# A change to a kernel

A Trainium2 kernel in raw Bass. Each change is traced through the code before it is run; then its result is given, and at the end why.

## The inputs

From the reference program:

~~~python
D_MODEL = 1024
BATCH = 1
SEQ = 1024
DEPTH = 1
ATTN_HEADS = 8
ATTN_HEAD_DIM = 64
ATTN_V_DIM = 2 * ATTN_HEAD_DIM
ROPE_THETA = 500000.0
ROPE_DIM = ATTN_HEAD_DIM // 4
Q_BLOCK = 128
GMLP_WIDTH = D_MODEL
GMLP_GROUPS = 8
GMLP_GROUP_DIM = GMLP_WIDTH // GMLP_GROUPS
GMLP_CHUNK = 128
PEER_HEADS = 8
PEER_KEYS = 128
PEER_EXPERTS = PEER_KEYS * PEER_KEYS
PEER_TOPK = 16
PEER_QDIM = 256
PEER_HALF = PEER_QDIM // 2
PEER_TOKEN_BLOCK = 128
NORM_EPS = 1e-6
N_MOD = 6
Q_COLS = ATTN_HEADS * 2 * ATTN_HEAD_DIM
K_COLS = ATTN_HEADS * 2 * ATTN_HEAD_DIM
V_COLS = ATTN_HEADS * ATTN_V_DIM
Z_COLS = 2 * GMLP_WIDTH
GATE_COLS = 2 * D_MODEL
IN_COLS = Q_COLS + K_COLS + V_COLS + Z_COLS + GATE_COLS
SPLITS = [Q_COLS, Q_COLS + K_COLS, Q_COLS + K_COLS + V_COLS, Q_COLS + K_COLS + V_COLS + Z_COLS]
kernel_name = "hybrid_diffattn_gmlp_peer_encoder"
~~~

The reference program's inputs, by name, type and shape:

~~~text
x: float32 [1, 1024, 1024]
c: float32 [1, 1024]
positions: int32 [1, 1024]
w_ada: float32 [1, 1024, 6144]
b_ada: float32 [1, 6144]
g_pre_mix: float32 [1, 1024]
g_post_mix: float32 [1, 1024]
w_in: float32 [1, 1024, 7168]
lambda_q1: float32 [1, 64]
lambda_k1: float32 [1, 64]
lambda_q2: float32 [1, 64]
lambda_k2: float32 [1, 64]
g_subln: float32 [1, 128]
w_attn_branch: float32 [1, 1024, 1024]
gmlp_ln_g: float32 [1, 1024]
gmlp_ln_b: float32 [1, 1024]
w_spatial: float32 [1, 8, 128, 128]
b_spatial: float32 [1, 8, 128]
w_gmlp_branch: float32 [1, 1024, 1024]
w_out: float32 [1, 1024, 1024]
g_pre_ffn: float32 [1, 1024]
g_post_ffn: float32 [1, 1024]
w_peer_q: float32 [1, 1024, 2048]
peer_sub_keys: float32 [1, 8, 2, 128, 128]
peer_u: float32 [1, 16384, 1024]
peer_v: float32 [1, 16384, 1024]
~~~

## The kernel

This version passes the check below. Parts that the changes do not touch are left out, as marked.

~~~python
import math
from contextlib import ExitStack
import numpy as np
import concourse.bass as bass
from concourse import mybir
F32 = mybir.dt.float32
F32R = mybir.dt.float32r
F16 = mybir.dt.float16
I32 = mybir.dt.int32
U32 = mybir.dt.uint32
ALU = mybir.AluOpType
ACT = mybir.ActivationFunctionType
AXX = mybir.AxisListType.X
P = 128
T = 1024
D = 1024
KT = D // P
TB = T // P
HALF = 512
# ... lines 20 to 23 left out
KEYS = 128
# ... lines 25 to 32 left out
ND = 4
NG = TB - ND
EARLY_DOTS = 144
Q0, K0, V0, ZU0, ZV0, GA0, GG0 = 0, 8, 16, 24, 32, 40, 48
class Layer:
# ... lines 38 to 53 left out
    def build(self):
        nc = self.nc
        with self.ctx:
# ... lines 57 to 72 left out
            self.route_scr = self.scratch("route_scratch", [KEYS, P, HALF])
            self.h2_scr = self.scratch("token_rows_scratch", [NG, P, D])
# ... lines 75 to 115 left out
    def conditioning(self, x):
# ... lines 117 to 129 left out
        with ExitStack() as s:
# ... lines 131 to 141 left out
            with nc.Block() as block:
# ... lines 143 to 169 left out
                def _(dve):
# ... lines 171 to 187 left out
                    link(dve.tensor_scalar(turns[:], turns[:], magic, None, ALU.subtract))
# ... lines 189 to 191 left out
                    for part in (c1, c2, c3):
                        link(dve.scalar_tensor_tensor(ang[:], turns[:], -part, ang[:], ALU.mult, ALU.add))
# ... lines 194 to 214 left out
                    link(dve.tensor_tensor(self.lam[:], lam2[:, 2:3], lam2[:, 3:4], ALU.subtract))
                    link(dve.tensor_scalar(self.lam[:], self.lam[:], LAMBDA_INIT, None, ALU.add))
    def broadcast_rows(self, pe, to, diag):
        for half in range(2):
            last = pe.matmul(to[half], self.ones_head[:], diag[:, half * HALF:(half + 1) * HALF], start=True, stop=True)
        return last
    def mean_square(self, name, src, rstd, sq, total=None, summed_before=False):
# ... lines 222 to 232 left out
        with ExitStack() as c:
# ... lines 234 to 237 left out
            with nc.Block() as block:
                @block.scalar
                def _(act):
# ... lines 241 to 248 left out
                    act.activation(rstd[:], ps[:, 2:4].rearrange("p b t -> p (b t)"), ACT.Copy).then_inc(copied, 1)
# ... lines 250 to 285 left out
    def rms_modulate(self, name, x, gain, shift, hi, lo, summed_before=False):
# ... lines 287 to 291 left out
        with ExitStack() as s:
# ... lines 293 to 295 left out
            with nc.Block() as block:
                @block.vector
                def _(dve):
# ... lines 299 to 303 left out
                    for k in range(KT):
# ... lines 305 to 307 left out
                        dve.tensor_tensor(lo[:, k], sq[:, k % 2], hi[:, k].bitcast(F32), ALU.subtract).then_inc(lo_done, 1)
                @block.scalar
                def _(act):
                    for k in range(KT):
# ... lines 312 to 314 left out
                        act.activation(hi[:, k], sq[:, k % 2], ACT.Copy).then_inc(hi_done, 1)
    def product3(self, pe, out, w_hi, w_lo, x_hi, x_lo, start, stop):
        pe.matmul(out, w_hi, x_hi, start=start, stop=False)
        pe.matmul(out, w_hi, x_lo, start=False, stop=False)
        return pe.matmul(out, w_lo, x_hi, start=False, stop=stop)
    def projection(self, name, wt, first, x_hi, x_lo, tiles, act_out=None, dve_out=None, pe_after=None, dve_after=None, pool_program=None,
                   segments=None, rows=None):
# ... lines 322 to 330 left out
        with ExitStack() as c:
# ... lines 332 to 335 left out
            per_tile, row_base = rows or (0, 0)
            if rows:
# ... lines 338 to 346 left out
            with nc.Block() as block:
                @block.sync
                def _(sp):
# ... lines 350 to 363 left out
                    if rows:
# ... lines 365 to 367 left out
                def _(act):
                    def split(j, s):
                        act.wait_ge(loaded[s], j * 8 + (16 - 8 * s))
                        act.wait_ge(product, j + 1)
                        act.activation(flat(w_hi, s), raw[:, s], ACT.Copy).then_inc(w_hi_done, 1)
                    def empty(j, s, own):
                        for i in range(per_tile):
# ... lines 375 to 377 left out
                            act.activation(r_out[:, slot], r_ps[slot], ACT.Copy).then_inc(r_copied, 1)
# ... lines 379 to 383 left out
                    for s in range(2):
                        split(s, s)
                    for begin, end, own, _ in segments:
                        with act.Fori(begin // 2, min(end // 2, turns - 1)) as it:
                            for s in range(2):
                                empty(it * 2 + s, s, own)
                                split(it * 2 + (2 + s), s)
# ... lines 391 to 393 left out
                def _(dve):
                    dve.sem_inc(w_split, 2)
                    def split(j, s):
                        dve.wait_ge(w_hi_done, j + 1)
                        dve.tensor_tensor(flat(w_lo, s), raw[:, s], flat(w_hi, s).bitcast(F32), ALU.subtract).then_inc(w_split, 1)
# ... lines 399 to 402 left out
                    for s in range(2):
                        split(s, s)
                    if dve_after is None:
                        for begin, end, _, own in segments:
                            with dve.Fori(begin // 2, min(end // 2, turns - 1)) as it:
                                for s in range(2):
                                    empty(it * 2 + s, s, own)
                                    split(it * 2 + (2 + s), s)
                        for s in range(2):
                            empty(tiles - 2 + s, s, own)
                    else:
                        empty(0, 0, dve_out)
                        split(2, 0)
                        with dve.Fori(0, turns - 2) as it:
                            for s in range(2):
                                empty(it * 2 + (1 + s), 1 - s, dve_out)
                                split(it * 2 + (3 + s), 1 - s)
                                dve_after(dve, it * 2 + s, s)
                        empty(tiles - 3, 1, dve_out)
                        split(tiles - 1, 1)
# ... lines 423 to 429 left out
                def _(pe):
                    pe.sem_inc(product, 2)
                    pe.sem_inc(emptied, 2)
                    if rows:
# ... lines 434 to 437 left out
                    def tile(j, s):
# ... lines 439 to 441 left out
                        for half in range(2):
                            t = slice(half * HALF, (half + 1) * HALF)
                            for k in range(KT):
                                if half * KT + k in rows_at:
                                    turn_rows(j, s, rows_at.index(half * KT + k))
                                last = self.product3(pe, self.psum[:, 2 * s + half], w_hi[:, s, k], w_lo[:, s, k],
# ... lines 448 to 473 left out
    def attention(self, h_hi, h_lo):
# ... lines 475 to 480 left out
        KK, QQ, VV = range(3)
# ... lines 482 to 504 left out
        with ExitStack() as c:
# ... lines 506 to 514 left out
            plain = self.sb(c, "att_plain", [P, 2, HALF])
            swung = self.sb(c, "att_swung", [P, HALF])
            prob = self.sb(c, "att_prob", [P, 2, T])
            amap = self.sb(c, "att_map", [P, 2, T])
            a_hi = self.sb(c, "att_a_hi_t", [P, KT, HALF], F32R)
            a_lo = self.sb(c, "att_a_lo_t", [P, KT, HALF], F32R)
# ... lines 521 to 523 left out
            o = self.sb(c, "att_o", [P, HALF])
            flat = lambda t, s: t[:, s].rearrange("p k n -> p (k n)")
            cols = lambda half: slice(half * HALF, (half + 1) * HALF)
# ... lines 527 to 546 left out
            SPLITS = {0: (QQ, 0), 2: (VV, 0), 4: (KK, 1)}
            with nc.Block() as block:
# ... lines 549 to 558 left out
                def _(act):
                    def split_weights(g, i):
# ... lines 561 to 563 left out
                        act.activation(flat(w_hi, r), raw[:], ACT.Copy).then_inc(w_hi_done, 1)
                    def copy(g, e):
                        act.wait_ge(projected, g.at(6, e + 5))
                        act.wait_ge(x_split, g.at(6, e + 5))
                        act.activation(plain[:, e % 2], job, ACT.Copy).then_inc(copied, 1)
                    def high(g, e):
                        i, half = HALVES[e]
                        if i == VV:
                            act.wait_ge(prepared, g.at(6, e + 1))
                            act.activation(v_hi[:, g.par, cols(half)], job, ACT.Copy).then_inc(x_hi_done, 1)
                        else:
                            act.wait_ge(rope, g.at(12, 3 * e + 3))
                            for m in range(2):
                                own = map_rows[m]
                                if i == KK:
                                    last = act.activation(k_both[own, g.par, m, cols(half)], plain[own, e % 2], ACT.Copy)
                                else:
                                    for rows in map_rows:
                                        last = act.activation(q_twice[rows, g.par, m, cols(half)], plain[own, e % 2], ACT.Copy)
# ... lines 583 to 589 left out
                    def turned_hi(h, b):
# ... lines 591 to 593 left out
                        act.activation(a_hi[:, :, (b % 4) * P:(b % 4 + 1) * P], turned.rearrange("p (k q) -> p k q", q=P),
                                       ACT.Copy).then_inc(a_hi_done, 1)
                    def out(h, half):
                        act.wait_ge(out_summed, h.at(2, half + 2))
                        act.wait_ge(stored[1 - half], h.at(16, 16 + 16 * half))
                        act.activation(o[:], o_acc, ACT.Copy).then_inc(out_copied, 1)
                        act.wait_ge(out_copied, h.at(2, half + 2))
                        act.dma_start(self.o_scr[bass.ds(h.at(1, 0), 1), :, cols(half)].rearrange("o p n -> (o p) n"),
                                      o[:]).then_inc(stored[half], 16)
                    def body(h, g):
                        for b in range(BPH):
# ... lines 605 to 612 left out
                            if g and b in SPLITS:
                                i, after = SPLITS[b]
# ... lines 615 to 638 left out
                def _(dve):
# ... lines 640 to 643 left out
                    def split_weights(g, i):
                        r = g.ring(i)
                        dve.wait_ge(w_hi_done, g.at(3, i + 1))
                        dve.tensor_tensor(flat(w_lo, r), raw[:], flat(w_hi, r).bitcast(F32), ALU.subtract).then_inc(w_split, 1)
                    def swing(g, e):
                        i, half = HALVES[e]
                        dve.wait_ge(prepared, g.at(6, e + 1))
                        dve.scalar_tensor_tensor(swung[:], job, SCALE if i == QQ else 1.0, self.sin[:, cols(half)],
                                                 ALU.mult, ALU.mult).then_inc(rope, 1)
                    def rope_sum(g, e):
                        i, half = HALVES[e]
                        x = plain[:, e % 2]
                        dve.scalar_tensor_tensor(x, x, SCALE if i == QQ else 1.0, self.cos[:, cols(half)],
# ... lines 657 to 659 left out
                    def low(g, e):
                        i, half = HALVES[e]
                        dve.wait_ge(x_hi_done, g.at(6, e + 1))
                        if i == VV:
                            last = dve.tensor_tensor(v_lo[:, g.par, cols(half)], job, v_hi[:, g.par, cols(half)].bitcast(F32), ALU.subtract)
                        else:
                            for m in range(2):
                                own = map_rows[m]
                                high = (k_both if i == KK else q_twice)[own, g.par, m, cols(half)].bitcast(F32)
                                to = k_both[map_rows[1 - m], g.par, m, cols(half)] if i == KK else q_lo[own, g.par, cols(half)]
                                last = dve.tensor_tensor(to, plain[own, e % 2], high, ALU.subtract)
# ... lines 671 to 676 left out
                    def combine(h, b):
# ... lines 678 to 685 left out
                        dve.scalar_tensor_tensor(amap[:, b % 2], prob[:, 0], zr[:, 0:1], prob[:, 1], ALU.mult, ALU.subtract)\
                           .then_inc(mixed, 1)
                    def turned_lo(h, b):
                        dve.wait_ge(a_hi_done, h.at(BPH, b + 1))
                        q = slice((b % 4) * P, (b % 4 + 1) * P)
                        dve.tensor_tensor(a_lo[:, :, q], turned.rearrange("p (k q) -> p k q", q=P),
                                          a_hi[:, :, q].bitcast(F32), ALU.subtract).then_inc(a_split, 1)
                    def body(h, g):
                        for b in range(BPH):
# ... lines 695 to 708 left out
                            if g and b in SPLITS:
                                i, after = SPLITS[b]
# ... lines 711 to 731 left out
                def _(pe):
# ... lines 733 to 739 left out
                    def project(g, e):
# ... lines 741 to 747 left out
                        for k in range(KT):
                            last = self.product3(pe, job, w_hi[:, r, k], w_lo[:, r, k], h_hi[:, k, cols(half)], h_lo[:, k, cols(half)],
# ... lines 750 to 760 left out
                    def scores(h, b):
# ... lines 762 to 764 left out
                        for m in range(2):
                            own = map_rows[m]
                            pe.wait_ge(exped, h.at(2 * BPH, 2 * b + m + 1))
                            for half in range(2):
                                to = ps[:, 2 * m + half]
                                pe.matmul(to, q_twice[:, h.par, m, q], k_both[:, h.par, m, cols(half)], start=True, stop=False)
                                last = pe.matmul(to, q_lo[own, h.par, q], k_both[own, h.par, m, cols(half)], start=False, stop=True)
# ... lines 772 to 778 left out
                    def times_v(h, half):
# ... lines 780 to 782 left out
                        for k in range(TB):
                            v = slice(k * P, (k + 1) * P)
                            last = self.product3(pe, o_acc, v_hi[:, h.par, v], v_lo[:, h.par, v],
# ... lines 786 to 812 left out
    def gmlp_and_gates(self, h_hi, h_lo):
# ... lines 814 to 825 left out
        with ExitStack() as c:
# ... lines 827 to 830 left out
            with ExitStack() as p:
# ... lines 832 to 881 left out
                self.projection("front", a["w_in"], ZU0, h_hi, h_lo, TILES, pool_program=pool_program, rows=(3, 0), segments=[
# ... lines 883 to 893 left out
            with nc.Block() as block:
                @block.tensor
                def _(pe):
                    for half in range(2):
                        last = pe.matmul(ps[:, half], self.ones_mean[:], total[:, half * HALF:(half + 1) * HALF], start=True, stop=True)
                    last.then_inc(mean_done, 1)
                @block.vector
                def _(dve):
                    dve.wait_ge(mean_done, 1)
                    for k in range(KT):
                        dve.tensor_tensor(zv[:, k], zv[:, k], ps[:, 0:2].rearrange("p b t -> p (b t)"), ALU.subtract).then_inc(centred, 1)
# ... lines 905 to 916 left out
    def spatial(self, zv, rstd, w, bias, tables):
# ... lines 918 to 936 left out
        with ExitStack() as c:
# ... lines 938 to 944 left out
            with nc.Block() as block:
# ... lines 946 to 967 left out
                def _(act):
                    act.wait_ge(tables, 32)
                    act.activation(w_hi[:], w[:], ACT.Copy).then_inc(w_hi_done, 1)
# ... lines 971 to 973 left out
                    def high(j, s):
                        act.wait_ge(v_turned, j + 1)
                        act.wait_ge(mixed, j + 1)
                        act.activation(v_hi[:, s], turned[s], ACT.Copy).then_inc(v_hi_done, 1)
# ... lines 978 to 986 left out
                def _(dve):
# ... lines 988 to 990 left out
                    dve.tensor_tensor(w_lo[:], w[:], w_hi[:].bitcast(F32), ALU.subtract).then_inc(w_split, 1)
                    def norm(j, s):
                        dve.tensor_tensor(v[:, s], zv[:, bass.ds(j, 1)].rearrange("p o t -> p (o t)"), rstd[:], ALU.mult).then_inc(normed, 1)
                    def low(j, s):
                        dve.wait_ge(v_hi_done, j + 1)
                        dve.tensor_tensor(v_lo[:, s], turned[s], v_hi[:, s].bitcast(F32), ALU.subtract).then_inc(v_split, 1)
# ... lines 997 to 1014 left out
                def _(pe):
# ... lines 1016 to 1024 left out
                    def mix(j, s):
                        pe.wait_ge(v_split, j + 1)
                        pe.wait_ge(biased, j + 1)
                        for k in range(TB):
                            cols = slice(k * P, (k + 1) * P)
                            wh = w_hi[:, bass.ds(j, 1)].rearrange("q o p -> q (o p)")
                            wl = w_lo[:, bass.ds(j, 1)].rearrange("q o p -> q (o p)")
                            pe.matmul(sv[s][:, cols], v_hi[:, s, cols], wh, start=True, stop=False)
                            pe.matmul(sv[s][:, cols], v_hi[:, s, cols], wl, start=False, stop=False)
                            last = pe.matmul(sv[s][:, cols], v_lo[:, s, cols], wh, start=False, stop=True)
# ... lines 1035 to 1051 left out
    def head_norm(self, o, hi, lo):
# ... lines 1053 to 1064 left out
        with ExitStack() as c:
            sq = self.sb(c, "head_sq", [P, 2, T])
            token = self.sb(c, "head_token", [P, HEADS * TB])
            with nc.Block() as block:
# ... lines 1069 to 1073 left out
                def _(act):
# ... lines 1075 to 1081 left out
                    for h in range(HEADS):
                        act.wait_ge(normed, h + 1)
                        act.activation(hi[:, h], o[:, h], ACT.Copy).then_inc(hi_done, 1)
# ... lines 1085 to 1095 left out
                def _(dve):
# ... lines 1097 to 1107 left out
                    for h in range(HEADS):
# ... lines 1109 to 1115 left out
                        dve.tensor_tensor(lo[:, h], o[:, h], hi[:, h].bitcast(F32), ALU.subtract).then_inc(lo_done, 1)
# ... lines 1117 to 1125 left out
    def attention_branch(self, wide, x_hi, x_lo, sg_hi, sg_lo):
# ... lines 1127 to 1132 left out
        with ExitStack() as c:
            gate = self.sb(c, "attn_gate", [P, 2, T])
            raw = self.sb(c, "attn_sg_raw", [P, 2, T])
            def act_out(act, j, s, acc, emptied):
                act.wait_ge(sg_loaded[s], j * 8 + (16 - 8 * s))
                act.activation(column(sg_hi, j), raw[:, s], ACT.Copy).then_inc(sg_hi_done, 1)
            def dve_out(dve, j, s, acc, emptied):
# ... lines 1140 to 1142 left out
                dve.tensor_tensor(column(sg_lo, j), raw[:, s], column(sg_hi, j).bitcast(F32), ALU.subtract).then_inc(sg_split, 1)
# ... lines 1144 to 1153 left out
    def spatial_branch(self, wide, x_hi, x_lo, m_hi, m_lo):
# ... lines 1155 to 1159 left out
        with ExitStack() as c:
            gate = self.sb(c, "spat_gate", [P, 2, T])
            term = self.sb(c, "spat_term", [P, 2, T])
            def act_out(act, j, s, acc, emptied):
                act.wait_ge(added, j + 1)
                act.activation(column(m_hi, j), column(wide, j), ACT.Copy).then_inc(m_hi_done, 1)
            def dve_out(dve, j, s, acc, emptied):
# ... lines 1167 to 1171 left out
                dve.tensor_tensor(column(m_lo, j), column(wide, j), column(m_hi, j).bitcast(F32), ALU.subtract).then_inc(m_split, 1)
            self.projection("spat", self.a["w_gmlp"], 0, x_hi, x_lo, KT, act_out=act_out, dve_out=dve_out,
                            pool_program=self.load_gates(gate, KT, g_loaded))
    def out_projection(self, wide, m_hi, m_lo, total):
        squared = self.sem("out_squared")
        summed = self.sem("out_summed")
        with ExitStack() as c:
            sq = self.sb(c, "out_sq", [P, 2, T])
            def act_out(act, j, s, acc, emptied):
                act.wait_ge(summed, j + 1)
                act.activation(sq[:, s], acc, ACT.Square).then_inc(squared, 1)
                act.activation(wide[:, bass.ds(j, 1)].rearrange("p o t -> p (o t)"), acc, ACT.Copy).then_inc(emptied, 1)
# ... lines 1184 to 1192 left out
            self.projection("out", self.a["w_out"], 0, m_hi, m_lo, KT, act_out=act_out, dve_out=dve_out, rows=(4, 3 * 4 * KT))
# ... lines 1194 to 1245 left out
    def route(self, h2_hi, h2_lo, lists):
        with ExitStack() as c:
            vals = self.sb(c, "top_vals", [P, TB, SIDES, TOPK])
            idxs = self.sb(c, "top_idxs", [P, TB, SIDES, TOPK], F16)
            self.side_tops(h2_hi, h2_lo, vals, idxs)
            self.stage_end()
            self.token_rows(h2_hi, h2_lo)
            self.stage_end()
            self.up_and_lists(vals, idxs, h2_hi, h2_lo, *lists)
            self.stage_end()
    def token_rows(self, h2_hi, h2_lo):
# ... lines 1257 to 1260 left out
        with ExitStack() as c:
            rows = self.sb(c, "h2_rows", [P, 2, D])
            to = [ps[:, 2 * s:2 * s + 2].rearrange("p b t -> p (b t)") for s in range(2)]
            with nc.Block() as block:
                @block.tensor
                def _(pe):
                    for g in range(NG):
                        if g >= 2:
                            pe.wait_ge(copied, g - 1)
                        tok = slice((ND + g) * P, (ND + g + 1) * P)
                        for k in range(KT):
                            at = to[g % 2][:, k * P:(k + 1) * P]
                            pe.matmul(at, h2_hi[:, k, tok].bitcast(F32), self.ident[:], start=True, stop=False)
                            last = pe.matmul(at, h2_lo[:, k, tok].bitcast(F32), self.ident[:], start=False, stop=True)
                        last.then_inc(turned, 1)
                @block.scalar
                def _(act):
                    for g in range(NG):
# ... lines 1279 to 1281 left out
                        act.activation(rows[:, g % 2], to[g % 2], ACT.Copy).then_inc(copied, 1)
                        act.wait_ge(copied, g + 1)
                        act.dma_start(self.h2_scr[g], rows[:, g % 2]).then_inc(stored[g % 2], 16)
                    for s in range(2):
                        act.wait_ge(stored[s], 16 * (NG // 2))
    def side_tops(self, h2_hi, h2_lo, vals, idxs):
# ... lines 1288 to 1297 left out
        with ExitStack() as c:
# ... lines 1299 to 1301 left out
            with nc.Block() as block:
# ... lines 1303 to 1306 left out
                def _(act):
                    act.wait_ge(keys_loaded, 16)
                    act.activation(k_hi[:], k_raw[:], ACT.Copy).then_inc(keys_hi_done, 1)
                @block.vector
                def _(dve):
                    dve.wait_ge(keys_hi_done, 1)
                    dve.tensor_tensor(k_lo[:], k_raw[:], k_hi[:].bitcast(F32), ALU.subtract).then_inc(keys_split, 1)
# ... lines 1314 to 1319 left out
            def act_out(act, j, s, acc, emptied):
                act.wait_ge(scored, j + 1)
                act.activation(q_hi[:, s], acc, ACT.Copy).then_inc(q_hi_done, 1)
            def dve_out(dve, j, s, acc, emptied):
                dve.wait_ge(q_hi_done, j + 1)
                dve.tensor_tensor(q_lo[:, s], acc, q_hi[:, s].bitcast(F32), ALU.subtract).then_inc(emptied, 1)
# ... lines 1326 to 1368 left out
            self.projection("rq", a["w_peer"], 0, h2_hi, h2_lo, SIDES, act_out=act_out, dve_out=dve_out,
                            pe_after=pe_after, dve_after=top)
    def up_and_lists(self, vals, idxs, h2_hi, h2_lo, expert_at, expert_of, weight_of, dots):
        nc, a, ps = self.nc, self.a, self.psum
        SEL = HEADS * TOPK
        GROUP, QUAD = 8, 4
        PIECES = 8
        GROUPS = P // GROUP
        QUADS = P // QUAD
        PER_BLOCK = 20
        AHEAD = 6
        UNITS = KT * (PER_BLOCK - AHEAD) // GROUPS
        C = KEYS
        LATE = ND * PER_BLOCK
# ... lines 1383 to 1388 left out
        onehots = self.sem("sc_onehots")
# ... lines 1390 to 1396 left out
        u_hi_done = self.sem("sc_u_hi")
        u_split = self.sem("sc_u_split")
        hidden = self.sem("sc_hidden")
        gelu_done = self.sem("sc_gelu")
        h_stored = [self.sem(f"sc_h_stored{s}") for s in range(2)]
        hid = [ps[:, s] for s in range(2)]
        U_RING = 4
        TAIL = C - LATE
        PER_CHUNK = EARLY_DOTS // TAIL
        EXP_AT, CHOSEN_AT, TURN_AT, LIST_AT = 4, 9, 11, 14
# ... lines 1407 to 1414 stand in the diff
            best = self.sb(c, "sc_best", [P, HEADS, TOPK])
            pos = self.sb(c, "sc_pos", [P, HEADS, TOPK], U32)
            pos_i = self.sb(c, "sc_pos_i", [P, 2, SEL], U32)
            pos_h = self.sb(c, "sc_pos_h", [P, 2, SEL], F16)
            norm = self.sb(c, "sc_norm", [P, 2, HEADS])
            picks = self.sb(c, "sc_picks", [P, 3, SEL])
            scaled = self.sb(c, "sc_scaled", [SEL, P])
            key_pair = self.sb(c, "sc_key_pair", [SEL, 2, P])
            weight_h = self.sb(c, "sc_weight_h", [SEL, P], F16)
            parts = self.sb(c, "sc_weight_parts", [SEL, 2, P])
# ... lines 1425 to 1431 left out
            u_raw = self.sb(c, "sc_u_raw", [P, 2, D])
            gelu = self.sb(c, "sc_gelu_t", [P, 2, HALF])
            rows = [w[:].rearrange("k s g n -> k (s g n)").bitcast(F32) for w in (away, second)]
            flat_cand = (cand[:].rearrange("p h a b -> p (h a b)"), cand2[:].rearrange("p h c -> p (h c)"))
            u_rows = [flat_cand[r // 2][:, r % 2 * D:(r % 2 + 1) * D] for r in range(U_RING)]
            with nc.Block() as block:
                @block.sync
                def _(sp):
                    dst = self.route_scr.rearrange("i j (b t) -> b j i t", t=P)
                    def load(j):
                        if j >= C:
                            return
                        if j >= 2:
                            sp.wait_ge(u_split, j - 1)
                        sp.dma_start(u_raw[:, j % 2], a["peer_uT"][j]).then_inc(u_loaded[j % 2], 16)
# ... lines 1447 to 1465 stand in the diff
                        sp.wait_ge(h_stored[s], 16 * (C // 2))
                @block.gpsimd
                def _(pool):
                    pool.iota(iota16[:], [[1, TOPK]], base=0, channel_multiplier=0, allow_small_or_imprecise_dtypes=True).then_inc(iotas, 1)
                    pool.iota(key_of[:], [[1, KEYS]], base=0, channel_multiplier=0, allow_small_or_imprecise_dtypes=True).then_inc(iotas, 1)
                    every_u = self.u_rows.rearrange("i j d -> (i j) d")
                    def fetch_u(n):
                        r = n % U_RING
                        if n >= U_RING:
                            pool.wait_ge(dotted, n - U_RING + 1)
# ... lines 1476 to 1489 stand in the diff
                    def do(ins):
                        n[0] += 1
                        ins.then_inc(chain, 1)
                    def all_so_far():
                        if n[0]:
                            dve.wait_ge(chain, n[0])
                    def routing(n, part):
                        b = n // 2 if n % 2 == 0 else ND + n // 2
                        g = b - ND
# ... lines 1499 to 1518 left out
                        if part == 0:
# ... lines 1520 to 1523 left out
                        elif part == 1:
                            for h in range(HEADS):
                                do(dve.match_replace(cand2[:, h], best[:, h, 0:8], cflat[h], LOWEST))
                        elif part == 2:
                            for h in range(HEADS):
                                do(dve.max_index(pos[:, h, 0:8], best[:, h, 0:8], cflat[h]))
                        elif part == 3:
# ... lines 1531 to 1535 left out
                            dve.tensor_tensor(weight, best[:], best[:, :, 0:1].to_broadcast([P, HEADS, TOPK]), ALU.subtract).then_inc(exp_in, 1)
                        elif part == 4:
                            for h in range(HEADS):
                                do(dve.max_index(pos[:, h, 8:16], best[:, h, 8:16], cand2[:, h]))
                        elif part == 5:
# ... lines 1541 to 1547 left out
                        elif part == 6:
                            picked(0)
                        elif part == 7:
                            matches(1)
                        elif part == 8:
                            picked(1)
                        elif part == 9:
# ... lines 1555 to 1566 left out
                        elif part == 10:
                            dve.wait_ge(chosen, n + 1)
                            do(dve.tensor_copy(expert_at[:, g], picks[:, 0]))
                        elif part == LIST_AT:
                            dve.wait_ge(turned, n + 1)
                            dve.tensor_copy(expert_of[:, g], ps[:, 2 + g % 2, 0:P]).then_inc(listed, 1)
                    def tables(b):
# ... lines 1574 to 1580 left out
                        do(dve.tensor_tensor(parts[:, 1], scaled[:], weight_h[:], ALU.subtract))
                        all_so_far()
                        dve.wait_ge(keys_ready, b + 1)
                        for q in range(GROUPS):
                            s = q % 2
                            if b or q >= 2:
                                dve.wait_ge(onehots, b * GROUPS + q - 1)
# ... lines 1588 to 1593 left out
                            dve.wait_ge(distances, b * GROUPS + q + 1)
                            dve.tensor_scalar(second[:, s].rearrange("k g n -> k (g n)"), away[:, s].rearrange("k g n -> k (g n)"),
                                              0.0, None, ALU.is_equal).then_inc(onehots, 1)
                            routing(2 * b + 1, q)
                        dve.wait_ge(onehots, (b + 1) * GROUPS)
                    def dot(n):
                        r, g = n % U_RING, n // P
                        if n % P == 0:
                            dve.wait_ge(rows_loaded[g], 16)
                        dve.wait_ge(u_got[r], 16 * (n // U_RING + 1))
                        dve.tensor_tensor_reduce(out=u_rows[r], in0=u_rows[r], in1=rows[g], scale=1.0, scalar=0.0,
                                                 op0=ALU.mult, op1=ALU.add, accum_out=dots[:, g, n % P:n % P + 1]).then_inc(dotted, 1)
                    dve.wait_ge(iotas, 2)
                    for b in range(ND):
                        for part in range(CHOSEN_AT + 1):
                            routing(2 * b, part)
                        tables(b)
                    dve.wait_ge(listed, NG)
                    for n in range(EARLY_DOTS):
                        dot(n)
                    dve.wait_ge(dotted, EARLY_DOTS)
                @block.scalar
                def _(act):
# ... lines 1617 to 1623 stand in the diff
                        if j >= 2:
                            act.wait_ge(h_stored[s], 16 * (j // 2))
# ... lines 1626 to 1635 stand in the diff
                        act.activation(weight, weight, ACT.Exp).then_inc(exp_out, 1)
                    def apart(b, q):
                        s = q % 2
                        if b or q >= 2:
                            act.wait_ge(onehots, b * GROUPS + q - 1)
                        for i in range(GROUP):
                            t = q * GROUP + i
                            last = act.activation(away[:, s, i], key_of[:], ACT.Abs, bias=key_pair[:, 1, t:t + 1], scale=-1.0)
                        last.then_inc(distances, 1)
                    for b in range(ND):
                        j = b * PER_BLOCK
# ... lines 1647 to 1654 left out
                        if b:
                            act.wait_ge(stored, 16 * PIECES * b)
                        made = AHEAD
                        for q in range(GROUPS):
                            for quad in (2 * q, 2 * q + 1):
                                act.wait_ge(matrices, b * QUADS + quad + 1)
                                act.activation(stage[:, :, quad * QUAD:(quad + 1) * QUAD].rearrange("j i t -> j t i"),
                                               ps[:, 4 + quad % 4].rearrange("j (t i) -> j t i", i=KEYS), ACT.Copy).then_inc(staged, 1)
                            if q + 2 < GROUPS:
                                apart(b, q + 2)
                            if q == EXP_AT:
                                exponentials(2 * b + 1)
                            if UNITS * (q + 1) >= KT * (made + 1 - AHEAD):
                                chunk(j + made)
                                made += 1
                        assert made == PER_BLOCK
                    for j in range(LATE, C):
                        chunk(j)
# ... lines 1673 to 1685 stand in the diff
                    for b in range(ND):
                        for i in range(AHEAD):
                            for k in range(KT):
                                piece(b * PER_BLOCK + i, k)
                        pe.wait_ge(chosen, 2 * b + 1)
                        if b:
                            pe.wait_ge(staged, b * QUADS)
                        for i in range(3):
                            last = pe.transpose(ps[:, 4, i * P:(i + 1) * P], picks[:, i], self.ident[:])
                        last.then_inc(turned, 1)
                        for q in range(GROUPS):
                            for unit in range(UNITS * q, UNITS * (q + 1)):
                                piece(b * PER_BLOCK + AHEAD + unit // KT, unit % KT)
                            pe.wait_ge(onehots, b * GROUPS + q + 1)
# ... lines 1700 to 1717 left out
                    for j in range(LATE, C):
                        for k in range(KT):
                            piece(j, k)
    def experts(self, y, expert_at, expert_of, weight_of, dots):
        nc, a, ps = self.nc, self.a, self.psum
        C = KEYS
        SEG = C // NG
        DOTS = P // SEG
        DOT_CHUNKS = (NG * P - EARLY_DOTS) // DOTS
# ... lines 1727 to 1731 left out
        rows_loaded = [self.sem(f"ex_rows_loaded{i}") for i in range(2)]
# ... lines 1733 to 1751 left out
        with ExitStack() as c:
# ... lines 1753 to 1755 left out
            g = self.sb(c, "g", [P, 2, HALF])
            h = self.sb(c, "h", [P, 2, HALF])
            act_hi = self.sb(c, "act_hi", [P, 4, HALF], F32R)
            act_lo = self.sb(c, "act_lo", [P, 4, HALF], F32R)
            rows = self.sb(c, "ex_rows", [P, 2, D])
# ... lines 1761 to 1769 left out
            with nc.Block() as block:
                @block.sync
                def _(sp):
                    for g2 in range(1, 3):
                        sp.dma_start(rows[:, g2 % 2], self.h2_scr[g2]).then_inc(rows_loaded[g2 % 2], 16)
                    for j in range(C):
                        s = j % 2
                        if j == SEG:
                            sp.wait_ge(dotted, 2 * P - EARLY_DOTS)
                            sp.dma_start(rows[:, 1], self.h2_scr[3]).then_inc(rows_loaded[1], 16)
# ... lines 1780 to 1787 left out
                def _(pool):
                    every_v = a["peer_v"].rearrange("i j d -> (i j) d")
                    every_u = self.u_rows.rearrange("i j d -> (i j) d")
                    def fetch_u(n):
                        r, i = n % U_RING, n - EARLY_DOTS
                        if i >= U_RING:
                            pool.wait_ge(dotted, i - U_RING + 1)
                        pool.indirect_dma_start(u_rows[:, r], None, every_u,
                                                bass.IndirectOffsetOnAxis(ap=expert_at[:, n // P, n % P:n % P + 1], axis=0)).then_inc(u_got[r], 16)
# ... lines 1797 to 1804 left out
                    for j in range(C):
                        if j < DOT_CHUNKS:
                            for i in range(DOTS):
                                fetch_u(EARLY_DOTS + j * DOTS + i)
                        fetch_v(j)
                @block.scalar
                def _(act):
                    def parts(j):
# ... lines 1813 to 1816 left out
                        act.activation(act_hi[:, ring], g[:, s], ACT.Copy).then_inc(a_hi_done, 1)
                        act.wait_ge(v_loaded[s], 16 * (j // 2 + 1))
                        act.activation(v_hi[:, ring], v_raw[:, s], ACT.Copy).then_inc(v_hi_done, 1)
                    def row_out(b):
                        act.wait_ge(mixed, 32 * (b + 1))
                        act.activation(row[:], row_ps, ACT.Copy).then_inc(row_copied, 1)
                    def place_row(b):
                        act.wait_ge(row_turned, b + 1)
                        tok = slice(HALF + b * P, HALF + (b + 1) * P)
                        act.activation(y[:, :, tok], turn_ps.rearrange("p (k t) -> p k t", t=P), ACT.Copy).then_inc(row_placed, 1)
                    def gates_curve(b):
                        if b:
                            act.wait_ge(dotted, P * (b + 1) - EARLY_DOTS)
                        act.activation(curve[:], dots[:, b % 2], ACT.Gelu_apprx_tanh).then_inc(curved, 1)
                    def gates_in(b):
# ... lines 1832 to 1835 left out
                        act.activation(spread[:, on:on + 32 * P].rearrange("p (t w) -> p t w", w=32)[:, :, 0:1].rearrange("p t w -> p (t w)"),
                                       gate_t, ACT.Copy).then_inc(spaced, 1)
                        if b:
                            place_row(b - 1)
                    for j in range(C):
# ... lines 1841 to 1848 left out
                def _(dve):
                    dve.memset(spread[:], 0.0).then_inc(zeroed, 1)
                    def dot(n):
                        r, b, i = n % U_RING, n // P, n - EARLY_DOTS
                        if i == 0 or n % P == 0:
                            dve.wait_ge(rows_loaded[b % 2], 16 * (b // 3 + 1))
                        dve.wait_ge(u_got[r], 16 * (i // U_RING + 1))
                        dve.tensor_tensor_reduce(out=u_rows[:, r], in0=u_rows[:, r], in1=rows[:, b % 2], scale=1.0, scalar=0.0,
                                                 op0=ALU.mult, op1=ALU.add, accum_out=dots[:, b % 2, n % P:n % P + 1]).then_inc(dotted, 1)
                    def add(pair, tiles):
                        for n in tiles:
                            to = y[:, n, 0:HALF]
# ... lines 1861 to 1865 left out
                    for j in range(C):
# ... lines 1867 to 1869 left out
                        if j == 0:
                            dve.memset(y[:, :, 0:HALF], 0.0).then_inc(zeroed, 1)
# ... lines 1872 to 1875 left out
                        next_dots = range(EARLY_DOTS + j * DOTS, EARLY_DOTS + (j + 1) * DOTS) if j < DOT_CHUNKS else range(0)
# ... lines 1877 to 1883 left out
                        dve.tensor_tensor(act_lo[:, ring], g[:, s], act_hi[:, ring].bitcast(F32), ALU.subtract).then_inc(a_split, 1)
# ... lines 1885 to 1887 left out
                        dve.tensor_tensor(v_lo[:, ring], v_raw[:, s], v_hi[:, ring].bitcast(F32), ALU.subtract).then_inc(v_split, 1)
# ... lines 1889 to 1898 left out
                    add(C // 2 - 1, range(KT))
                @block.tensor
                def _(pe):
# ... lines 1902 to 1912 left out
                    def mix(m, half):
# ... lines 1914 to 1920 left out
                        for lane in range(LANES):
                            t = lane * 32 + at
                            first = 32 * t + on - at
                            last = pe.matmul(ps[lane * 32:(lane + 1) * 32, 4 + half], spread[:, first:first + 32],
                                             v_rows[:, r * LANES + lane, half * HALF:(half + 1) * HALF], start=at == 0, stop=at == 31)
                        if half == 1:
                            last.then_inc(mixed, 1)
                    for pair in range(C // 2):
# ... lines 1929 to 1933 left out
                        for n in range(KT):
# ... lines 1935 to 1937 left out
                            for i in range(2):
                                ring = (2 * pair + i) % 4
                                last = self.product3(pe, ps[:, n % 4], v_hi[:, ring, d], v_lo[:, ring, d], act_hi[:, ring], act_lo[:, ring],
# ... lines 1941 to 1996 left out
~~~

## The check

Each version is built for the chip and then run in the instruction-level simulator with its race detector on. The run must end, and the outputs must be finite and agree with the reference within bounds. A version can fail by a data race, a semaphore race, a deadlock, NaN or inf, wrong values, a read of memory that it has not written, or a refusal by the build. The simulator fills memory that was never written with NaN and refuses most reads of bytes that still belong to an earlier tile. The race detector takes semaphore waits and drains, with what follows from them, as order. Queue order serves between TensorE's matmuls and transposes, except in the row-tile case below; on another engine it does not order a compute instruction's write after an earlier compute instruction's read, whatever the distance. It also counts as data races, when nothing orders them, two engines on one PSUM bank and 32-partition quadrant, reads included; two matmuls from different row tiles of one tiling mode into one bank and quadrant; and two Pool instructions in which different Q7 cores both read or both write the same 16 partitions, the cores being counted from each operand's start partition. A wait on an engine's compute instruction covers its earlier compute instructions. Most reads of SBUF or PSUM bytes last written under another tensor's name are refused, padding included.

## Change 1, to the kernel above

~~~diff
--- before.py
+++ after.py
@@ -1407,8 +1407,9 @@
         rows_loaded = [self.sem(f"sc_rows_loaded{s}") for s in range(2)]
         u_got = [self.sem(f"sc_u_got{r}") for r in range(U_RING)]
         dotted = self.sem("sc_dotted")
-        u_hi = [h2_hi[:, 2 * s:2 * s + 2, HALF:T] for s in range(2)]
-        u_lo = [h2_lo[:, 2 * s:2 * s + 2, HALF:T] for s in range(2)]
+        SPLITS = 4
+        u_hi = [h2_hi[:, 2 * r:2 * r + 2, HALF:T] for r in range(SPLITS)]
+        u_lo = [h2_lo[:, 2 * r:2 * r + 2, HALF:T] for r in range(SPLITS)]
         with ExitStack() as c:
             cand = self.sb(c, "sc_cand", [P, HEADS, TOPK, TOPK])
             cand2 = self.sb(c, "sc_cand2", [P, HEADS, TOPK * TOPK])
@@ -1447,19 +1448,23 @@
                     def store(b, piece):
                         k = slice(piece * KEYS // PIECES, (piece + 1) * KEYS // PIECES)
                         sp.dma_start(dst[b, :, k], stage[:, k]).then_inc(stored, 16)
-                    load(0)
-                    load(1)
+                    FIRST = 2 + SPLITS
+                    for j in range(FIRST):
+                        load(j)
                     for b in range(ND + 1):
+                        if b == ND:
+                            sp.wait_ge(onehots, ND * GROUPS)
+                            sp.dma_start(rows[0], self.h2_scr[0]).then_inc(rows_loaded[0], 16)
                         if b:
                             sp.wait_ge(staged, QUADS * b)
                         if b == ND:
-                            for g in range(2):
-                                sp.dma_start(rows[g], self.h2_scr[g]).then_inc(rows_loaded[g], 16)
+                            sp.dma_start(rows[1], self.h2_scr[1]).then_inc(rows_loaded[1], 16)
                         for i in range(PER_BLOCK):
-                            if b and i < PIECES:
-                                store(b - 1, i)
-                            load(b * PER_BLOCK + 2 + i)
-                    for j in range((ND + 1) * PER_BLOCK + 2, C):
+                            if b and i < PIECES // 2:
+                                store(b - 1, 2 * i)
+                                store(b - 1, 2 * i + 1)
+                            load(b * PER_BLOCK + FIRST + i)
+                    for j in range((ND + 1) * PER_BLOCK + FIRST, C):
                         load(j)
                     sp.wait_ge(stored, 16 * PIECES * ND)
                     for s in range(2):
@@ -1476,14 +1481,16 @@
                         pool.indirect_dma_start(u_rows[r], None, every_u,
                                                 bass.IndirectOffsetOnAxis(ap=expert_at[:, n // P, n % P:n % P + 1], axis=0)).then_inc(u_got[r], 16)
                     for j in range(C):
-                        s = j % 2
-                        if j >= LATE:
-                            if j == LATE:
+                        s, r = j % 2, j % SPLITS
+                        pool.wait_ge(u_hi_done, j + 1)
+                        pool.tensor_tensor(u_lo[r], u_raw[:, s].rearrange("p (h n) -> p h n", h=2), u_hi[r].bitcast(F32), ALU.subtract).then_inc(u_split, 1)
+                        if j >= LATE + SPLITS - 1:
+                            if j == LATE + SPLITS - 1:
                                 pool.wait_ge(listed, NG)
                             for i in range(PER_CHUNK):
-                                fetch_u((j - LATE) * PER_CHUNK + i)
-                        pool.wait_ge(u_hi_done, j + 1)
-                        pool.tensor_tensor(u_lo[s], u_raw[:, s].rearrange("p (h n) -> p h n", h=2), u_hi[s].bitcast(F32), ALU.subtract).then_inc(u_split, 1)
+                                fetch_u((j - LATE - SPLITS + 1) * PER_CHUNK + i)
+                    for n in range(EARLY_DOTS - (SPLITS - 1) * PER_CHUNK, EARLY_DOTS):
+                        fetch_u(n)
                 @block.vector
                 def _(dve):
                     n = [0]
@@ -1617,7 +1624,7 @@
                     def split(j):
                         s = j % 2
                         act.wait_ge(u_loaded[s], 16 * (j // 2 + 1))
-                        act.activation(u_hi[s], u_raw[:, s].rearrange("p (h n) -> p h n", h=2), ACT.Copy).then_inc(u_hi_done, 1)
+                        act.activation(u_hi[j % SPLITS], u_raw[:, s].rearrange("p (h n) -> p h n", h=2), ACT.Copy).then_inc(u_hi_done, 1)
                     def chunk(j):
                         s = j % 2
                         act.wait_ge(hidden, j + 1)
@@ -1626,10 +1633,10 @@
                         act.activation(gelu[:, s], hid[s], ACT.Gelu_apprx_tanh).then_inc(gelu_done, 1)
                         act.wait_ge(gelu_done, j + 1)
                         act.dma_start(self.h_scr[j], gelu[:, s]).then_inc(h_stored[s], 16)
-                        if j + 2 < C:
-                            split(j + 2)
-                    split(0)
-                    split(1)
+                        if j + SPLITS < C:
+                            split(j + SPLITS)
+                    for j in range(SPLITS):
+                        split(j)
                     weight = picks[:, 2]
                     def exponentials(n):
                         act.wait_ge(exp_in, n + 1)
@@ -1673,13 +1680,13 @@
                 @block.tensor
                 def _(pe):
                     def piece(j, k):
-                        s = j % 2
+                        s, r = j % 2, j % SPLITS
                         if k == 0:
                             pe.wait_ge(u_split, j + 1)
                             if j >= 2:
                                 pe.wait_ge(gelu_done, j - 1)
                         part, cols = k // 4, slice((k % 4) * P, (k % 4 + 1) * P)
-                        last = self.product3(pe, hid[s], u_hi[s][:, part, cols], u_lo[s][:, part, cols], h2_hi[:, k, 0:HALF], h2_lo[:, k, 0:HALF],
+                        last = self.product3(pe, hid[s], u_hi[r][:, part, cols], u_lo[r][:, part, cols], h2_hi[:, k, 0:HALF], h2_lo[:, k, 0:HALF],
                                              k == 0, k == KT - 1)
                         if k == KT - 1:
                             last.then_inc(hidden, 1)
~~~

### Trace

**Step 1. The diff, hunk by hunk.**
- Views: `u_hi`, `u_lo` grow from 2 to 4 entries, `h2_hi/h2_lo[:, 2*r:2*r+2, HALF:T]`, r = 0..3, so k tiles 4..7 of the upper token half are newly overwritten.
- sync: `FIRST = 6` loads up front; `rows[0]` is fetched after `onehots`, `rows[1]` after `staged`; stores go two per trip; load indices shift by 4.
- gpsimd: the subtraction comes before the fetches; fetches start at j = 83; nine trail the loop.
- scalar: `split` writes `u_hi[j % SPLITS]`; `chunk(j)` splits j+4; four splits come first.
- tensor: `piece` reads `u_hi[r]`, `u_lo[r]`, r = j % 4. `hid[s]` stays on j % 2.

**Step 2. Is the newly overwritten half still needed?** `token_rows` reads tokens `(ND + g) * P` onward, all k, before a `stage_end()`. In this stage `piece` reads only `h2_hi[:, k, 0:HALF]` and `h2_lo[:, k, 0:HALF]`. Experts read later tokens from `self.h2_scr`. Views 0..3 cover tiles 0-1, 2-3, 4-5, 6-7, disjoint and inside KT = 8. Each view is [P, 2, 512], matching `u_raw` rearranged with h=2. The omitted allocations might alias that half, but no printed line does so. No conflict shows.

**Step 3. The u_raw ring, still two deep.** load(j) overwrites slot j % 2, last used by split j-2 on scalar and the subtraction j-2 on Pool. `sp.wait_ge(u_split, j - 1)` means subtraction j-2 is complete, and it waited `u_hi_done` j-1, so the scalar read is complete too. By hand: loads 0 and 1 are free; load(2) needs u_split 1; load(5) needs 4. Splits 0..3 are issued without chunk waits, and Pool subtracts 0..3, so 4 arrives. load(6) needs 5: split(4), issued in chunk(0) once load(4) has landed. `u_loaded[s]` cannot have two loads in flight, since load(j+2) follows u_split j+1, which follows the scalar wait on load j.

**Step 4. The split ring, now four deep.** Does split(j+4) overwrite data that TensorE still reads? chunk(j) first has `act.wait_ge(hidden, j + 1)`, raised by the last matmul of chunk j; PE completes matmuls in order. Trip j = 0: hidden 1, then `u_hi[0]` is rewritten. Middle j = 41: hidden 42, then split(45), r = 1, same as 41 % 4. Last: j = 123 splits 127, r = 3; 124 + 4 is not below C. Pool writes `u_lo[r]` after u_hi_done j+5, which follows hidden j+1. Pool's own earlier read of `u_hi[r]` for j is covered as well, since PE waited u_split j+1. Both halves of the ring are ordered.

**Step 5. PE and hid.** hid parity and `gelu_done, j - 1` are unchanged. `piece` waits `u_split, j + 1` at k == 0, which covers both `u_lo[r]` and, through Pool's wait, `u_hi[r]`.

**Step 6. Can sync and scalar lock over stores?** At block b, sync has already issued loads up to 20b+5. The last, load(20b+5), needs u_split 20b+4, hence split 20b+3, issued in chunk(20b-1). That chunk is made at q = 15 of block b-1: UNITS = 8*14//16 = 7, and 7*16 = 112 >= 8*(19+1-6) = 112. It thus precedes block b. Then staged 32b is met, stores 0,1 go out, and load(20b+6) needs chunk(20b); load(20b+7) chunk(20b+1); load(20b+8) chunk(20b+2); then stores 6,7 go out. The scalar wait `stored, 16 * PIECES * b` needs all eight. The lines before it are omitted, yet `made = AHEAD` and the final assert imply that chunks 20b..20b+5 are issued in this region. The old order needed chunk(20b+4) before its eighth store (load(20b+8) waiting u_split 20b+7, split 20b+6, from chunk j-2), so the new requirement is weaker. In the other direction, chunk(20b+2) needs load(20b+6), which waits only on staged of the previous block. No circle forms.

**Step 7. Stores and their count.** i = 0..3 gives pieces 0,1 / 2,3 / 4,5 / 6,7: eight per block, 32 in all, agreeing with `16 * PIECES * ND`. stage is rewritten only after stored 128b, so a later block's increments cannot fill an earlier wait.

**Step 8. rows[0] over away.** `sp.wait_ge(onehots, ND * GROUPS)` is 64. Each group's `second` write, which reads `away[:, s]`, raises onehots once, and the code's own counts `b * GROUPS + q - 1` agree with one per group. At 64 all vector reads of `away` are done, and scalar writes of `away` precede them through `distances`. Does TensorE read `away`? The matmul lines 1700-1717 are omitted; printed uses make `away` only the distance from which `second` is derived. The view is 2*8*128 fp16 = 4096 bytes, exactly D fp32. `rows[1]` lies over `second`, which TensorE may read; its fetch stays behind staged 128, reached after scalar's `matrices` waits. Both overlays are guarded, the first given that PE does not read the distances.

**Step 9. Does sync reach the rows fetch?** It must first issue load(85), needing u_split 84, Pool's subtraction 83. Its split comes from chunk(79). Pool performs subtraction 83 before `pool.wait_ge(listed, NG)` because the order was swapped and the start moved to 83. `listed` 4 comes from routing(7, 14), needing `turned` from PE, not Pool's later work. onehots 64 comes from vector before dots. All are reachable.

**Step 10. Pool fetches against dots.** j = 83: fetch 0,1,2, no dotted wait. j = 84: subtraction 84 needs split(84) from chunk(80), whose load(84) was already issued. Then fetch 3,4,5; n = 4 needs dotted 1, so dot(0), so rows_loaded[0], issued before load(86). Good. Last trip j = 127: (127-83)*3 = 132..134. The tail is 144-9 = 135..143. Total 144, each once. Subtraction 127 follows fetch 131, which needs dotted 128, n = 127, group 0. Fetch 132 needs dot(128) and `rows[1]`, guarded by staged. No dependence returns to chunk 127.

**Step 11. Ring u_rows and u_got.** fetch n waits dotted n-3, so dot n-4 is complete and has consumed its own u_got; no two fetches share a semaphore in flight. The first fetch overwrites `cand`/`cand2` after listed 4, a vector instruction issued after all routing reads and after the `expert_at` copies at part 10.

**Step 12. Load count.** Loads are 0..5, then 6..105 over five blocks, then range(106, 128): all 128 once.

**Step 13. Legality and values.** The Pool subtraction keeps SBUF operands starting at partition 0, with each core on its own partitions; its F32R output and operand kinds are as before. Arithmetic per chunk is the same. No allocation is added.

**Step 14. Weighing.** Every printed dependence closes. The riskiest new access is the early DMA into `rows[0]` over `away`, closed by `sp.wait_ge(onehots, ND * GROUPS)`; next is the overwrite of tiles 4..7, closed by the stage end after `token_rows`. What remains is omitted aliasing or an unseen TensorE read. The forecast is that the version passes.

Verdict before the run: it passes the check (chance of passing: 88 in 100).

### Result

The version passed the check. It also gave the right result on a Trainium2 chip.

## Why change 1 passed

A near version deadlocked:

~~~text
DeadlockException: Deadlock detected!
simulate(): machine quiescent with 6 timeline(s) still parked — deadlock:
  Core 0: PL waits for DVE, DVE waits for SP, SP waits for PL.
  The program has branches, so an instruction said to be still to come may never run.
  Core 0: PL is stuck at I-9102 (RegisterMove, just before kernel.py:1481): sc_dotted (Sem127) is 0 and must be >= 1. DVE I-30917 (ISA, kernel.py:1609) would add 1, but comes 2 instructions after I-11711, where DVE is stuck; 143 more instructions would add to it.
[cut]
~~~

From that version to this one:

~~~diff
--- before.py
+++ after.py
@@ -1485,9 +1485,11 @@
                         pool.wait_ge(u_hi_done, j + 1)
                         pool.tensor_tensor(u_lo[r], u_raw[:, s].rearrange("p (h n) -> p h n", h=2), u_hi[r].bitcast(F32), ALU.subtract).then_inc(u_split, 1)
-                        if j >= LATE:
-                            if j == LATE:
+                        if j >= LATE + SPLITS - 1:
+                            if j == LATE + SPLITS - 1:
                                 pool.wait_ge(listed, NG)
                             for i in range(PER_CHUNK):
-                                fetch_u((j - LATE) * PER_CHUNK + i)
+                                fetch_u((j - LATE - SPLITS + 1) * PER_CHUNK + i)
+                    for n in range(EARLY_DOTS - (SPLITS - 1) * PER_CHUNK, EARLY_DOTS):
+                        fetch_u(n)
                 @block.vector
                 def _(dve):
~~~

The likeliest break is the start of the gathers. `fetch_u(4)` is the first with `pool.wait_ge(dotted, n - U_RING + 1)`, here `dotted` 1. That needs `dot(0)`, hence `rows_loaded[0]`. The sync queue issues that DMA only at `b == ND`, after `load(85)`, which waits `u_split` 84, so Pool's subtraction 83.

In this version the fetches begin at j = 83, each after its own subtraction. `fetch_u(4)` falls at j = 84, with 85 subtractions issued, so sync can pass `load(85)`.

The near version started at `j >= LATE`, 80. `fetch_u(4)` fell at j = 81, with `u_split` at most 82, while `load(84)` already needs 83. The message shows this circle: "PL waits for DVE, DVE waits for SP, SP waits for PL", `sc_dotted` 0 where 1 is needed, with 1 + 143 increments to come, the 144 dots. The exact load at which sync parks is likely, its line being cut. Raising the threshold by `SPLITS - 1` removes the circle; the trailing loop supplies fetches 135..143.

The deciding rule comes from the code: each queue meets its waits in program order, and sync now runs four loads further ahead. The run on the chip agreed.

The trace in hindsight. The forecast was right. Steps 9 and 10 decided it: `load(85)` needs subtraction 83, and `fetch_u(4)` comes at j = 84, after it. Step 6 has one false phrase: `load(20b+6)` "waits only on staged of the previous block". It also waits `u_split` 20b+5, as the same step had used; no circle follows, since that needs only chunk(20b). Step 6's placing of chunks before `stored`, step 8's view that TensorE does not read `away`, and step 2's absence of aliasing rested on left-out lines. The passing run settles these for the simulator, and the right result on the chip is consistent with them.

To carry over. When a prefetch on one queue is deepened, recount which consumer step each later DMA on that queue now needs. Then check that the consumer's engine does not first block on something that DMA feeds.
